# A change to a kernel

A Trainium2 kernel in Tile. Each change is traced through the code before it is run; then its result is given, and at the end why.

## The inputs

From the reference program:

~~~python
D_MODEL = 1024
BATCH = 1
SEQ = 1024
DEPTH = 2
GRID_W = 64
CTX_LEN = 256
EPS = 1e-6
F_GROUPS = 4
F_GROUP_DIM = D_MODEL // 16
F_WIDTH = F_GROUPS * F_GROUP_DIM
M_HEADS = 4
M_HEAD_DIM = 3 * D_MODEL // 32
M_WIDTH = M_HEADS * M_HEAD_DIM
M_CHUNK = 64
K_CONV = 5
A_HEADS = 4
A_NOPE = 64
A_ROPE = 32
A_V = 3 * D_MODEL // 32
A_WIDTH = A_HEADS * A_V
Q_LORA = D_MODEL // 4
KV_LORA = D_MODEL // 8
Q_BLOCK = 128
ROPE_THETA = 10000.0
MLP_HIDDEN = 4 * D_MODEL
IN_WIDTHS = (F_WIDTH, M_WIDTH, M_WIDTH, M_WIDTH, M_WIDTH, 4 * M_HEADS, Q_LORA, KV_LORA, A_ROPE)
IN_WIDTH = F_WIDTH + 4 * M_WIDTH + 4 * M_HEADS + Q_LORA + KV_LORA + A_ROPE
MIX_WIDTH = F_WIDTH + M_WIDTH + A_WIDTH
kernel_name = "hybrid_fourier_mlstm_mla_dit_block"
_drawn_inputs = setup_inputs
def setup_inputs(seed: int = 0) -> dict:
    key = jax.random.key(seed)
    ks = jax.random.split(key, 24)
    nrm = lambda k, shape, s: jax.random.normal(k, shape, jnp.float32) * s
    gain = lambda k, shape: 1.0 + 0.02 * jax.random.normal(k, shape, jnp.float32)
    f_bias = jnp.linspace(3.0, 6.0, M_HEADS, dtype=jnp.float32)
    z = jnp.zeros((M_HEADS,), jnp.float32)
    gate_base = jnp.concatenate([z, f_bias, z, f_bias])
    return {
        "x": nrm(ks[0], (BATCH, SEQ, D_MODEL), 1.0),
        "c": nrm(ks[1], (BATCH, D_MODEL), 1.0),
        "ctx": nrm(ks[2], (BATCH, CTX_LEN, D_MODEL), 1.0),
        "c_ctx": nrm(ks[3], (D_MODEL,), 1.0),
        "w_mod": nrm(ks[4], (DEPTH, D_MODEL, 6 * D_MODEL), 0.5 * D_MODEL ** -0.5),
        "b_mod": nrm(ks[5], (DEPTH, 6 * D_MODEL), 0.01),
        "g_norm1": gain(ks[6], (DEPTH, D_MODEL)),
        "g_norm2": gain(ks[7], (DEPTH, D_MODEL)),
        "w_in": nrm(ks[8], (DEPTH, D_MODEL, IN_WIDTH), D_MODEL ** -0.5),
        "b_gates": gate_base[None, :] + nrm(ks[9], (DEPTH, 4 * M_HEADS), 0.1),
        "conv_qk": nrm(ks[10], (DEPTH, K_CONV, 2 * M_WIDTH), K_CONV ** -0.5),
        "g_mlstm": gain(ks[11], (DEPTH, M_WIDTH)),
        "g_q_norm": gain(ks[12], (DEPTH, Q_LORA)),
        "g_kv_norm": gain(ks[13], (DEPTH, KV_LORA)),
        "w_uq": nrm(ks[14], (DEPTH, Q_LORA, A_HEADS * (A_NOPE + A_ROPE)), Q_LORA ** -0.5),
        "w_ukv": nrm(ks[15], (DEPTH, KV_LORA, A_HEADS * (A_NOPE + A_V)), KV_LORA ** -0.5),
        "w_out": nrm(ks[16], (DEPTH, MIX_WIDTH, D_MODEL), MIX_WIDTH ** -0.5),
        "w_up": nrm(ks[17], (DEPTH, D_MODEL, MLP_HIDDEN), D_MODEL ** -0.5),
        "w_down": nrm(ks[18], (DEPTH, MLP_HIDDEN, D_MODEL), MLP_HIDDEN ** -0.5),
        "g_final": gain(ks[19], (D_MODEL,)),
    }
def setup_inputs(seed=0):
    import zlib
    import numpy as np
    out = dict(_drawn_inputs(seed))
    spreads = {}
    factors = {'ctx': 3.681,
     'g_norm1': 8.0,
     'g_norm2': 4.488,
     'g_mlstm': 8.0,
     'g_q_norm': 8.0,
     'g_kv_norm': 8.0,
     'g_final': 2.858}
    for name, (base, spread) in spreads.items():
        noise = np.random.default_rng([zlib.crc32(name.encode()), seed]).standard_normal(out[name].shape)
        drawn = base * np.exp(spread * noise) if base else spread * noise
        out[name] = __import__('jax').numpy.asarray(drawn.astype(out[name].dtype))
    for name, factor in factors.items():
        out[name] = (out[name] * factor).astype(out[name].dtype)
    return out
~~~

## The kernel

This version passes the check below. Parts that the changes do not touch are left out, as marked.

~~~python
from contextlib import ExitStack
import concourse.bass as bass
import concourse.tile as tile
from concourse import mybir
F32 = mybir.dt.float32
F32R = mybir.dt.float32r
I32 = mybir.dt.int32
AF = mybir.ActivationFunctionType
ALU = mybir.AluOpType
AX = mybir.AxisListType
PSUM = bass.MemoryType.PSUM
D = 1024
NL = 1024
NCX = 256
NT = NL + NCX
EPS = 1e-6
HID = 4096
BLK = [(0, 512, 0), (512, 512, 0), (1024, 256, 1)]
V_C, V_BM, V_G1, V_G2, V_GF, V_CV, V_GM, V_GQ, V_GK, V_BG = 0, 16, 112, 128, 144, 152, 212, 218, 222, 224
NV = 226
C_ID, C_CC, C_SS, C_MK, C_AR, C_RP, C_AC = 0, 128, 256, 384, 640, 1152, 2176
NCST = 2178
BIG = 1e30
RM = (0.5, 0.8)
GR = (2, 0, 2, 2, 2, 1)
RF = 0.18
LT = (3,)
PK0 = (1, 2, 4, 5, 7)
PK1 = (4, 5, 6)
PO = (7, 4, 0, 1, 5, 2, 3, 6)
UA = "GGV"
UL = "GGV"
FA = "V"
LF = "GV"
DA = "GVVV"
DL = "GV"
RQ = "MAAV"
NQ = (3, 8)
GU = 7
SE = ((1, 1), (1, 0))
GL = 100
TQ = 1
LNE = (0, 1)
GN = (2, 2, 2, 2)
GPT = ('VPVP',) * 4
UA0 = (0, 1)
PB = ((1, 4, 2), (2, 3, 2))
PTL = ("VG", "VGG")
TB = 2
O2 = 1
WO = ((), ("p",))
XQ = (0, 1)
KR = ((1, 0), (1, 0))
PSO = "gtm"
AQ = (6, 6, 1, 1)
RL = 5
KO = (2, 3, 4, 5, 6, 7, 0, 1)
XJ = (4, 6)
ML = (1, 1, 1, 1, 0, 1, 0, 1)
def build(tc, A, out, dbg=None):
    nc = tc.nc
    uid = [0]
    def nm(s):
        uid[0] += 1
        return f"{s}_{uid[0]}"
    seen, alias = {}, {}
    def T(pool, shape, dt=F32, tag=None, **kw):
        if tag in alias:
            tag, kw = alias[tag], {}
            if isinstance(tag, tuple):
                pool, tag = tag
        assert kw == seen.setdefault((id(pool), tag), kw) or not kw, tag
        kw = seen[(id(pool), tag)]
        return pool.tile(list(shape), dt, tag=tag, name=nm(tag), **kw)
    keep = []
    class Pools:
        def __init__(self):
            self.l = []
        def __call__(self, name, bufs=1, side="left", space=None):
            kw = dict(name=nm(name), bufs=bufs, reuse_waits="tile")
            if space is not None:
                kw["space"] = space
            else:
                kw["side"] = side
            cm = tc.tile_pool(**kw)
            p = cm.__enter__()
            keep.append(p)
            self.l.append(cm)
            return p
        def close(self):
            for cm in reversed(self.l):
                cm.__exit__(None, None, None)
            self.l = []
    V, S, G, PE = nc.vector, nc.scalar, nc.gpsimd, nc.tensor
    def f32(ap):
        return ap.bitcast(F32)
    dram = Pools()
    dp = dram("dram", space=bass.MemoryType.DRAM)
    def DT(name, shape):
        return T(dp, shape, F32, tag=name)
    cpool = Pools()
    cst = cpool("const")
    ident = T(cst, [128, 128], tag="cst")
    nc.sync.dma_start(ident, A["cst"][:, :128])
    vec = T(cst, [128, NV], tag="vec")
    nc.sync.dma_start(vec, A["vec"])
    ones = T(cst, [128, 128], tag="ones")
    V.memset(ones, 1.0)
    modT = [T(cst, [128, 2, 48], tag=f"mod{l}") for l in range(2)]
    Gm = [[T(cst, [128, 2, 8], tag=f"G{l}{i}") for i in range(2)] for l in range(2)]
# ... lines 111 to 114 left out
    def mm3(ps, lh, ll, rh, rl, first, last, rlast=0):
        PE.matmul(ps, lh, rh, start=first, stop=False)
        if rlast:
            PE.matmul(ps, ll, rh, start=False, stop=False)
            PE.matmul(ps, lh, rl, start=False, stop=last)
            return
        PE.matmul(ps, lh, rl, start=False, stop=False)
        PE.matmul(ps, ll, rh, start=False, stop=last)
    def split(dst, src, hi=None, lo=None):
        (hi or S).activation(dst[0], src, AF.Copy) if (hi is None or hi is S) else hi.tensor_copy(dst[0], src)
        (lo or G).tensor_tensor(dst[1], src, f32(dst[0]), ALU.subtract)
    ring = None
    hk = {}
    def behind(*names):
        st = ExitStack()
        for n in names:
            if n is not None:
                st.enter_context(tc.issue_after(hk[n].ins))
        return st
    NRING = 10
    wcnt = [0, 9]
    def wunit(src, f=None):
        f = T(ring, [128, 512], tag="wf", bufs=3) if f is None else f
        nc.sync.dma_start(f, src)
        r = T(ring, [128, 2, 512], F32R, tag="wr", bufs=NRING)
        wcnt[0] += 1
        split((r[:, 0], r[:, 1]), f, lo=V if wcnt[0] < wcnt[1] and wcnt[0] % 2 else G)
        return r
# ... lines 143 to 157 left out
    def rstd_bcast(ss, n, width, pool, psp, tag, eng=None):
# ... lines 159 to 161 left out
        for t in range(nt):
            hk["sum"] = PE.matmul(pa[:, t:t + 1], ss[:, t * 128:(t + 1) * 128], ones[:, 0:1], start=True, stop=True)
        v = T(pool, [128, 4], tag="rb_v")
        V.tensor_scalar(v[:, :nt], pa[:, :nt], 1.0 / width, EPS, ALU.mult, ALU.add)
        y = T(pool, [128, 4], tag="rb_y")
        rstd_small(y[:, :nt], v[:, :nt], nt, pool, eng=eng)
        pb = pt if n <= 256 else T(psp, [128, 512], tag=tag)
        for t in range(nt):
            hk["R"] = PE.matmul(pb[:, t * 128:(t + 1) * 128], y[:, t:t + 1].to_broadcast([128, 128]), ident, start=True, stop=True)
        return pb
    xs = [DT(f"xs{b}", [128, 8, BLK[b][1]]) for b in range(3)]
    dq = DT("dq", [384, NT])
# ... lines 174 to 186 left out
    def gemv_v(l, tiles, psp, tag, pool, wt):
        ga = T(cst, [128, 2, 48], tag="ga")
        for kh in range(2):
            cb = []
            for w in range(2):
                pc = T(psp, [128, 512], tag=tag)
                for t in range(4):
                    PE.matmul(pc[:, t * 128:(t + 1) * 128], cf[:, 4 * kh + t, w:w + 1].to_broadcast([128, 128]), ident, start=True, stop=True)
                cb.append(pc)
                yield
            for j in tiles:
                f = T(wt[0], [128, 512], tag=wt[1])
                nc.sync.dma_start(f, A["w_mt"][l, j, :, 512 * kh:512 * kh + 512])
                for w in range(2):
                    junk = T(cst, [128, 512], mybir.dt.bfloat16, tag="junk")
                    V.scalar_tensor_tensor(junk, f, 1.0, cb[w], ALU.mult, ALU.mult, accum_out=(ga, modT[l])[kh][:, w, j:j + 1])
                yield
        a, n = tiles[0], len(tiles)
        r = slice(a, a + n)
        m = modT[l][:, :, r]
        V.tensor_tensor(m, m, ga[:, :, r], ALU.add)
        V.tensor_tensor(m, m, vec[:, V_BM + 48 * l + a:V_BM + 48 * l + a + n].unsqueeze(1).to_broadcast([128, 2, n]), ALU.add)
        for i in range(2):
            if 8 + 24 * i in tiles:
                make_G(l, i)
        yield
    def pull(g, n):
        for _ in range(n):
            try:
                next(g)
            except StopIteration:
                return False
        return True
    def make_G(l, i, a=0, b=8):
        for w in range(2):
            sc = modT[l][:, w, 8 + 24 * i + a:8 + 24 * i + b]
            V.scalar_tensor_tensor(Gm[l][i][:, w, a:b], sc, 1.0, vec[:, (V_G1, V_G2)[i] + 8 * l + a:(V_G1, V_G2)[i] + 8 * l + b],
                                   ALU.add, ALU.mult)
    def accum_ss(ss, x, j, pool, n, eng=None):
        if j == 0:
            S.activation(ss[:, :n], x, AF.Square)
        else:
            sq = T(pool, [128, 512], tag="sq")
            S.activation(sq[:, :n], x, AF.Square)
            (eng or G).tensor_tensor(ss[:, :n], ss[:, :n], sq[:, :n], ALU.add)
    def modulate(l, i, b, xt, ss, h, pool, psp, tag):
        n, w = BLK[b][1], BLK[b][2]
        R = rstd_bcast(ss, n, D, pool, psp, tag)
# ... lines 235 to 245 left out
    def open_ring(sd):
        nonlocal ring
        ring = Pools()
        rp = ring("ring", side=sd)
        closer, ring = ring, rp
        return closer
    def open_big(sd, b):
        p = Pools()
        big[b] = p("big", side=sd)
        return p
    def h_tile(b):
        return T(big[b], [128, 2, 8, BLK[b][1]], F32R, tag=f"A{b}")
# ... lines 258 to 261 left out
    def open_ip(sd):
        p = Pools()
        e = p("ev", side=sd)
        w = p("wk", side=sd)
        seen[(id(e), "ev")] = dict(bufs=2)
        seen[(id(w), "gt")] = dict(bufs=2)
        alias["gst"] = alias["vo"] = alias["ev"] = (e, "ev")
        return p, w
# ... lines 270 to 279 left out
    def in_psum(order_="mtg"):
        p = Pools()
        q = {c: p("ps" + c, bufs=4 if c == "m" else 2, space=PSUM) for c in order_}
        return p, q["m"], q["t"], q["g"]
# ... lines 284 to 290 left out
    def load_x(b):
        t0, n, _ = BLK[b]
        if b:
            S.copy(xT[b][:, :, 0:1], modT[0][:, 0, XJ[b - 1]:XJ[b - 1] + 1].unsqueeze(1).to_broadcast([128, 8, 1]))
        for q in range(4):
            nc.sync.dma_start(xT[b][:, 2 * q:2 * q + 2], A["x"][:, 2 * q:2 * q + 2, t0:t0 + n])
# ... lines 297 to 307 left out
        if b == 0:
            R = rstd_bcast(ss[b], n, D, wk, pst, "t", eng=G)
# ... lines 310 to 313 left out
    def unit(l, u, own=None):
        return [wunit(A["w_in"][l, u, :, 2 * q:2 * q + 2, :].rearrange("p k m -> p (k m)"),
                      own[q // 2][:, q % 2] if isinstance(own, list) else xT[1][:, own + q] if own is not None else None).rearrange("p l (k m) -> p l k m", k=2) for q in range(4)]
    def mod0(b, ks):
        n, w = BLK[b][1], BLK[b][2]
        for k in ks:
            x, h = xT[b][:, k], hT[b]
            V.tensor_scalar(x, x, Gm[0][0][:, w, k:k + 1], modT[0][:, w, k:k + 1], ALU.mult, ALU.add)
            split((h[:, 0, k], h[:, 1, k]), x, lo=(G, V)[ML[k]])
# ... lines 323 to 325 left out
    def bcast_c():
        for w in range(2):
            for kh in range(2):
                pc = T(psm, [128, 512], tag="mm")
                for t in range(4):
                    PE.matmul(pc[:, t * 128:(t + 1) * 128], cf[:, 4 * kh + t, w:w + 1].to_broadcast([128, 128]), ident, start=True, stop=True)
                S.copy(cb[:, w, 512 * kh:512 * kh + 512], pc)
    gbuf = T(big[1], [128, 8, 1024], tag="A1")
    gcnt = [0]
    def gemv0(js, low, pat):
        pm = T(psg, [128, 512], tag="gv")
        for i, j in enumerate(js):
            f = gbuf[:, gcnt[0] % 8]
            gcnt[0] += 1
            if pat[i] == "P":
                nc.sync.dma_start(f, A["w_md"][j])
                with tc.high_priority(offset=-low):
                    for k in range(8):
                        PE.matmul(pm[:, 2 * j:2 * j + 2], f[:, k * 128:(k + 1) * 128], cf[:, k], start=k == 0, stop=k == 7)
                m = modT[0][:, :, j]
                V.tensor_tensor(m, pm[:, 2 * j:2 * j + 2], vec[:, V_BM + j:V_BM + j + 1].to_broadcast([128, 2]), ALU.add)
            else:
                nc.sync.dma_start(f, A["w_mt"][0, j])
# ... lines 349 to 372 left out
    for l in range(2):
# ... lines 374 to 384 left out
        def bpull(n):
            with tc.high_priority(offset=0):
                pull(gv, n)
        def fm(r, i, b):
            bpull(rate)
            n = BLK[b][1]
            ps = T(psm, [128, 512], tag="mm")
            sl = slice(i * 128, (i + 1) * 128)
            for k in range(8):
                w_ = r[k // 2]
                mm3(ps[:, :n], w_[:, 0, k % 2, sl], w_[:, 1, k % 2, sl], hT[b][:, 0, k, :], hT[b][:, 1, k, :], k == 0, k == 7, RL & 2)
            return ps
# ... lines 397 to 401 left out
        def fetch():
            if todo:
                ahead.append(unit(l, todo.pop(0)))
        def unit_(pre=True):
            if pre:
                fetch()
            return ahead.pop(0)
        nlow = 0
        def lownorm(r, tiles, b, g, dst):
# ... lines 411 to 423 left out
            R = rstd_bcast(s2, n, 128 * len(tiles), wk, pst, "t", eng=LNE[l] and G)
# ... lines 425 to 500 left out
        V.tensor_scalar(lf, ab, 2.0, None, ALU.add)
        V.reciprocal(lf, lf)
        V.tensor_tensor(ab, ab, lf, ALU.mult)
        zz = T(gp, [104, 128], tag="zz")
# ... lines 505 to 553 left out
        for d in range(2):
            nc.sync.dma_start(mc[64 * d:64 * d + 40, 0:1], dmb[40 * d:40 * d + 40])
            nc.sync.dma_start(mc[64 * d:64 * d + 40, 1:2], dnu[40 * d:40 * d + 40])
        nc.sync.dma_start(decb, ddc.to_broadcast([96, 80]))
        V.tensor_scalar(cm, cm, mc[:, 0:1], None, ALU.max)
        nc.sync.dma_start(dM, cm)
# ... lines 560 to 574 left out
        for n_, ti in enumerate((4, 5, 2, 3, 0, 1)):
            rate = GR[2 + n_ // 2]
            if ti % 2 == 0:
                r = unit_()
                if ti == 0:
                    ps = T(pst, [128, 512], tag="t")
                    for q, src in enumerate((a_, wkr, cm)):
                        PE.transpose(ps[:, 104 * q:104 * q + 104], src, ident[:104, :104])
                    for q, dst in enumerate((aT, wkT, flT)):
                        S.copy(dst, ps[:, 104 * q:104 * q + 104])
# ... lines 585 to 610 left out
        for b in ((0, 2, 1) if ctx_all else (2, 0, 1)):
            v_tiles(r, 1, b)
            p0 = tc.cur_priority
            if b < 2 or ctx_all:
                v_tiles(r1, 2, b)
        pull(gv, 1000)
        gpp.close()
        cv.close()
# ... lines 619 to 629 left out
        kp = mx("kp", side=side)
        atp = mx("at", side=side)
        f0 = mx("f0", side=side)
        psS = mx("psS", bufs=PB[l][0], space=PSUM)
        psV = mx("psV", bufs=1, space=PSUM)
        psM = mx("psM", bufs=PB[l][1], space=PSUM)
        lq = Pools()
        psL = lq("psL", bufs=PB[l][2], space=PSUM)
        def tok(ci):
            return slice(ci * 128, (ci + 1) * 128)
        def fourier(fo):
# ... lines 641 to 648 left out
            CC, SS = cc[:, 0], cc[:, 1]
            for i in range(2):
# ... lines 651 to 653 left out
                yt = T(fo, [128, NT], tag="yt")
                yield
                for (o, N, scl) in ((0, NL, 1.0), (NL, NCX, 2.0))[:2 if ctx_all else 1]:
                    lat = N == NL
                    H = N // 2
# ... lines 659 to 676 left out
                    else:
                        fl = [up, um]
                        sp_ = up[:, H:H + 1]
                    yield
                    ucs = []
                    for src, M in zip(fl, (CC, SS)):
                        ps = T(psL, [128, 512], tag="l")
                        for j in range(H // 128):
                            PE.matmul(ps[:, j * 128:(j + 1) * 128], src[:, j * 128:(j + 1) * 128], M, start=True, stop=True)
                        uc = T(fo, [128, 2, 512], F32R, tag="uc", bufs=2)
                        split((uc[:, 0, :H], uc[:, 1, :H]), ps[:, :H], lo=V)
                        ucs.append(uc)
                    uh = T(fo, [1, 2, 128], F32R, tag="uh")
                    ps = T(psL, [128, 512], tag="l")
                    PE.matmul(ps[0:1, 0:128], sp_, CC, start=True, stop=True)
                    split((uh[:, 0], uh[:, 1]), ps[0:1, :128], lo=V)
                    yield
                    pp = []
                    for q in range(2):
                        pa = T(psL, [128, 512], tag="l")
                        for e in ((1, 0) if lat else (0,)):
# ... lines 698 to 705 left out
                            if special:
                                nr = 256 if lat else H
                                PE.matmul(pa[:, cols], uh[:, 0], ar[:, :nr], start=False, stop=False)
                                PE.matmul(pa[:, cols], uh[:, 1], ar[:, :nr], start=False, stop=True)
                        pp.append(pa)
                    pa, pb = pp
                    bs = T(fo, [128, 512], tag="bs")
                    S.activation(bs[:, :H], pb[:, :H], AF.Copy, scale=scl)
                    fw = yt[:, o:o + H]
                    bw = yt[:, o + H + 1:o + N][:, ::-1]
                    if lat:
                        v2 = lambda a: a.rearrange("p (e r) -> p e r", e=2)
                        V.scalar_tensor_tensor(fw.rearrange("p (r e) -> p e r", e=2), v2(pa), scl, v2(bs), ALU.mult, ALU.subtract)
                        V.scalar_tensor_tensor(bw[:, 0::2], pa[:, 256:512], scl, bs[:, 256:512], ALU.mult, ALU.add)
                        V.scalar_tensor_tensor(bw[:, 1::2], pa[:, 1:256], scl, bs[:, 1:256], ALU.mult, ALU.add)
                    else:
                        V.scalar_tensor_tensor(fw, pa[:, :H], scl, bs[:, :H], ALU.mult, ALU.subtract)
                        V.scalar_tensor_tensor(bw, pa[:, 1:H], scl, bs[:, 1:H], ALU.mult, ALU.add)
                    pc = T(psL, [128, 512], tag="l")
                    nt = 2 if lat else 1
                    for j in range(nt):
                        for hl in range(2):
                            PE.matmul(pc[:, 0:2], ucs[0][:, hl, j * 128:(j + 1) * 128], acol, start=(j + hl == 0), stop=False)
                    for hl in range(2):
                        PE.matmul(pc[:, 0:2], uh[:, hl], acol[0:1, :], start=False, stop=hl == 1)
                    S.activation(yt[:, o + H:o + H + 1], pc[:, 0:1], AF.Copy, scale=scl)
                    yield
                nc.sync.dma_start(dy[sl, :nn], yt[:, :nn])
        def mlstm(mlp_):
            msk = T(mlp_, [128, 2, 128], tag="msk")
            nc.sync.dma_start(msk, A["cst"][:, C_MK:C_MK + 256].rearrange("p (d t) -> p d t", d=2))
            def load_v(ci):
                vc = T(mlp_, [128, 4, 97], tag="vc", bufs=2)
                G.memset(vc[:, :, 96:97], 1.0)
                nc.sync.dma_start(vc[:, :, 0:96], dv[tok(ci), 0:384].rearrange("t (h e) -> t h e", h=4))
                return vc
# ... lines 742 to 744 left out
            for p in range(9):
                for d in range(2):
# ... lines 747 to 751 left out
                    for h in range(4):
                        PE.transpose(ps[:, h * 96:(h + 1) * 96], kc[:, h, :], ident[:96, :96])
                    kt = T(mlp_, [128, 512], tag="tm", bufs=2)
                    S.copy(kt[:, :384], ps[:, :384])
                    wcol = wkT[:, 64 * d + ci:64 * d + ci + 31:10]
                    wv = T(mlp_, [128, 4, 128], tag="Mb", bufs=2)
                    G.tensor_tensor(wv[:, :, :97], vc, wcol.unsqueeze(2).to_broadcast([128, 4, 97]), ALU.mult)
                    pc = T(psL, [128, 512], tag="l")
                    for h in range(4):
                        PE.matmul(pc[:96, h * 97:(h + 1) * 97], kt[:, h * 96:(h + 1) * 96], wv[:, h, :97], start=True, stop=True)
                    C = T(mlp_, [96, 4, 128], tag=("qw", "Wb")[d], bufs=2)
                    pv = pc[:96, :388].rearrange("p (h e) -> p h e", h=4)
                    if p == 0:
                        S.copy(C[:, :, :97], pv)
# ... lines 766 to 770 left out
                    nc.sync.dma_start(dC[d, ci].rearrange("p (h e) -> p h e", h=4), C[:, :, :97])
                    yield
            def tail(ci, hs, mo):
                hsum = hs[0]
# ... lines 775 to 780 left out
                rstd_small(y4, v4, 4, mlp_)
                V.tensor_tensor(hsum, hsum, y4.unsqueeze(2).to_broadcast([128, 4, 96]), ALU.mult)
                hf = hsum.rearrange("p h e -> p (h e)")
                V.scalar_tensor_tensor(mo, mo, 1.0, hf, ALU.add, ALU.mult)
                pt = T(psL, [128, 512], tag="l")
                for i in range(3):
                    PE.transpose(pt[:, i * 128:(i + 1) * 128], mo[:, i * 128:(i + 1) * 128], ident)
                ym = T(mlp_, [128, 3, 128], tag="ym", bufs=2)
                for i in range(3):
# ... lines 790 to 792 left out
            for ci in range(10 if ctx_all else 8):
# ... lines 794 to 801 left out
                for h in range(4):
                    PE.matmul(sp[:, h * 128:(h + 1) * 128], kc[:, h, :], qc[:, h, :], start=True, stop=True)
                ssb = T(mlp_, [128, 512], tag="ssb")
                S.copy(ssb, sp)
                yield
                hs = []
                for d in range(2):
                    Mb = T(mlp_, [128, 4, 128], tag="Mb", bufs=2)
                    Wb = T(mlp_, [96, 4, 128], tag="Wb", bufs=2)
                    for src, dst, np_ in ((dM, Mb, 128), (dW, Wb, 96)):
                        v_ = src[64 * d:64 * d + 40].rearrange("(h c) t -> h c t", h=4)[:, ci, :]
                        nc.sync.dma_start(dst, v_.unsqueeze(0).to_broadcast([np_, 4, 128]))
                    tm = T(mlp_, [128, 4, 128], tag="tm", bufs=2)
                    G.tensor_tensor(tm, msk[:, d].unsqueeze(1).to_broadcast([128, 4, 128]), Mb, ALU.subtract)
                    for h in range(4):
                        col = 64 * d + 10 * h + ci
# ... lines 818 to 820 left out
                    if not first:
                        pi = order[d][order[d].index(ci) - 1]
                        qw = T(mlp_, [96, 4, 128], tag="qw", bufs=2)
                        G.tensor_tensor(qw, qc, Wb, ALU.mult)
                        Cp = T(mlp_, [96, 4, 97], tag="Cp", bufs=2)
                        nc.sync.dma_start(Cp, dC[d, pi].rearrange("p (h e) -> p h e", h=4))
                    po = T(psL, [128, 512], tag="l")
                    for h in range(4):
                        o = po[:, h * 97:(h + 1) * 97]
                        PE.matmul(o, tm[:, h], vc[:, h], start=True, stop=first)
                        if not first:
                            PE.matmul(o, qw[:, h], Cp[:, h], start=False, stop=True)
                    pv = po[:, :388].rearrange("p (h e) -> p h e", h=4)
                    dn = T(mlp_, [128, 4], tag="dn", bufs=2)
                    fl = flT[:, 64 * d + ci:64 * d + ci + 31:10]
                    V.scalar_tensor_tensor(dn, pv[:, :, 96], -1.0, fl, ALU.mult, ALU.max)
                    V.tensor_tensor(dn, pv[:, :, 96], dn, ALU.max)
                    V.reciprocal(dn, dn)
                    hd = T(mlp_, [128, 4, 96], tag=f"hd{d}", bufs=2)
                    V.tensor_tensor(hd, pv[:, :, 0:96], dn.unsqueeze(2).to_broadcast([128, 4, 96]), ALU.mult)
                    hs.append(hd)
                    yield
                    if d == 1 and pend is not None:
                        tail(*pend)
                        yield
                pend = (ci, hs, mo)
            tail(*pend)
            yield
        scale = 96.0 ** -0.5
        rope = T(kp, [128, NL], tag="rope")
        nc.sync.dma_start(rope[64:128], A["cst"][64:128, C_RP:C_RP + NL])
        KT = [T(xp0, [128, 4096], F32R, tag="x0")[:97, :2 * NT].rearrange("p (l t) -> p l t", l=2), T(kp, [97, 2, NT], F32R, tag="KT")]
        Vt = [T(atp, [128, 2, 2, 2, 97], F32R, tag=f"Vt{i}") for i in range(5)]
        Qs, Pr = {}, {}
        def k_rope():
            for i in range(2):
                G.memset(f32(KT[i][96:97, 0]), -1.0)
                G.memset(f32(KT[i][96:97, 1]), 0.0)
            for i in range(5):
                G.memset(f32(Vt[i][:, 0, :, :, 96:97]), 1.0)
                G.memset(f32(Vt[i][:, 1, :, :, 96:97]), 0.0)
            for b in range(3):
                t0, n, w = BLK[b]
                tt = slice(t0, t0 + n)
                kr = krw[64:96, tt]
                if w == 0:
                    kr = T(kp, [96, 512], tag="qf")[64:96, :n]
                    t1 = T(kp, [96, 512], tag="q1")
                    V.tensor_tensor(kr, krw[64:96, tt], rope[64:96, tt], ALU.mult)
                    V.tensor_tensor(t1[64:96, :n], krw[96:128, tt], rope[96:128, tt], ALU.mult)
                    V.tensor_tensor(kr, kr, t1[64:96, :n], ALU.add)
                for i in range(2):
                    split((KT[i][64:96, 0, tt], KT[i][64:96, 1, tt]), kr, lo=(G, V)[KR[l][(2 * b + i) % len(KR[l])]])
        def v_piece(hp, t2):
            ps = T(psM, [128, 512], tag="m")
            cols = slice(256 + 192 * hp, 256 + 192 * hp + 192)
            for i in range(2):
                t = tok(2 * t2 + i)
                mm3(ps[:, 192 * i:192 * i + 192], ckn[:, 0, t], ckn[:, 1, t], wkv[:, 0, cols], wkv[:, 1, cols], True, True)
            v = Vt[t2].rearrange("p l t h e -> p l (t h) e")
            split((v[:, 0, :, 0:96], v[:, 1, :, 0:96]), ps[:, :384].rearrange("p (a e) -> p a e", e=96), lo=V)
        def k_piece(h, b):
            t0, n, w = BLK[b]
            tt = slice(t0, t0 + n)
            ps = T(psM, [128, 512], tag="m")
            cols = slice(64 * h, 64 * h + 64)
            mm3(ps[:64, :n], wkv[:, 0, cols], wkv[:, 1, cols], ckn[:, 0, tt], ckn[:, 1, tt], True, True, RL & 8)
            K = KT[h % 2]
            split((K[0:64, 0, tt], K[0:64, 1, tt]), ps[:64, :n], lo=V)
        def q_piece(h, b):
            t0, n, w = BLK[b]
            tt = slice(t0, t0 + n)
            Q = T(kp, [97, 2, 512], F32R, tag="Q", bufs=3)
            ps = T(psM, [128, 512], tag="m")
            for k in range(2):
                cols = slice(512 * k + 128 * h, 512 * k + 128 * h + 128)
                mm3(ps[:, :n], wq[:, 0, cols], wq[:, 1, cols], cqn[:, 0, k, tt], cqn[:, 1, k, tt], k == 0, k == 1, RL & 8)
            qf = T(kp, [96, 512], tag="qf")
            if w == 0:
                S.copy(qf[:64, :n], ps[:64, :n])
                q1 = T(kp, [96, 512], tag="q1")
                V.tensor_tensor(qf[64:96, :n], ps[64:96, :n], rope[64:96, tt], ALU.mult)
                V.tensor_tensor(q1[64:96, :n], ps[96:128, :n], rope[96:128, tt], ALU.mult)
                V.tensor_tensor(qf[64:96, :n], qf[64:96, :n], q1[64:96, :n], ALU.add)
            else:
                S.copy(qf[:, :n], ps[:96, :n])
            split((Q[:96, 0, :n], Q[:96, 1, :n]), qf[:, :n], lo=G)
            Qs[h, b] = Q
        def max_piece(h, qb, qs, i):
            Q, K = Qs[h, qb], KT[h % 2]
            if (h, qb) not in Pr:
                Pr[h, qb] = T(atp, [128, 4, 4], tag="mx", bufs=2)
            t0, n, _ = BLK[i]
            ps = T(psM, [128, 512], tag="m")
            PE.matmul(ps[:, :n], Q[:96, 0, qs * 128:qs * 128 + 128], K[:96, 0, t0:t0 + n], start=True, stop=True)
            V.tensor_reduce(Pr[h, qb][:, qs, i:i + 1], ps[:, :n], AX.X, ALU.max)
        def max_row(h, qb, kbs):
            Q, nq = Qs[h, qb], BLK[qb][1]
            nt = nq // 128
            m1 = T(atp, [128, 4], tag="m1", bufs=2)
            V.tensor_reduce(m1[:, :nt], Pr[h, qb][:, :nt, kbs[0]:kbs[-1] + 1], AX.X, ALU.max)
            pr = T(psM, [128, 512], tag="m")
            for t in range(nt):
                PE.transpose(pr[0:1, t * 128:(t + 1) * 128], m1[:, t:t + 1], ident)
            split((Q[96:97, 0, :nq], Q[96:97, 1, :nq]), pr[0:1, :nq], lo=V)
        def prepare(h, qb):
            kbs = [0, 1, 2] if qb < 2 else [2]
            r = [lambda: q_piece(h, qb)]
            r += [lambda qs=qs, i=i: max_piece(h, qb, qs, i) for qs in range(BLK[qb][1] // 128) for i in kbs]
            return r + [lambda: max_row(h, qb, kbs)]
        def finish(h, qb, po):
            q0, nq, w = BLK[qb]
            tt = slice(q0, q0 + nq)
            ya = T(atp, [97, 512], tag="ya", bufs=2)
            S.copy(ya[:, :nq], po[:97, :nq])
            V.reciprocal(ya[96:97, :nq], ya[96:97, :nq])
            yield
            pb = T(psM, [128, 512], tag="m")
            PE.matmul(pb[:96, :nq], ones[96:97, :96], ya[96:97, :nq], start=True, stop=True)
            V.tensor_tensor(ya[:96, :nq], ya[:96, :nq], pb[:96, :nq], ALU.mult)
            nc.sync.dma_start(dy[640 + 96 * h:736 + 96 * h, tt], ya[:96, :nq])
        xT, ss, yT, wo = [None] * 3, [None] * 3, [None] * 3, []
        def wtile(src):
            return [wunit(src[:, 512 * q:512 * q + 512]).rearrange("p l (k m) -> p l k m", k=4) for q in range(2)]
        def x_tiles(pool, bs_):
            for b in bs_:
                xT[b] = T(pool, [128, 8, BLK[b][1]], tag=f"x{b}")
                ss[b] = T(pool, [128, BLK[b][1]], tag=f"ss{b}")
        def load_y(b):
            t0, n, w = BLK[b]
            yT[b] = h_tile(b)
            for k in KO:
                yf = T(wk, [128, 512], tag=("yf", "yf2")[k % 2])
                nc.sync.dma_start(yf[:, :n], dy[k * 128:(k + 1) * 128, t0:t0 + n])
                split((yT[b][:, 0, k], yT[b][:, 1, k]), yf[:, :n], lo=V)
        def out_tile(j, b):
            t0, n, w = BLK[b]
            r = wo[j]
            xo = T(wk, [128, 512], tag="xo", bufs=2)
            nc.sync.dma_start(xo[:, :n], xs[b][:, j] if l else A["x"][:, j, t0:t0 + n])
            ps = T(psm, [128, 512], tag="mm")
            for k in KO:
                mm3(ps[:, :n], r[k // 4][:, 0, k % 4], r[k // 4][:, 1, k % 4], yT[b][:, 0, k], yT[b][:, 1, k], k == KO[0], k == KO[-1], RL & 4)
            V.scalar_tensor_tensor(xT[b][:, j], ps[:, :n], modT[l][:, w, 16 + j:17 + j], xo[:, :n], ALU.mult, ALU.add)
            accum_ss(ss[b], xT[b][:, j], j, wk, n)
            (nc.sync, nc.scalar)[XQ[l] if b == 0 else 0].dma_start(xs[b][:, j], xT[b][:, j])
        mlq = Pools()
        gm_ = mlstm(mlq("ml", side=other))
        bg = [k_rope] + [lambda b=b: k_piece(0, b) for b in (2, 0, 1)] + prepare(0, 0) + [lambda t=t: v_piece(0, t) for t in range(5)]
        p1 = tc.cur_priority - p0
        for f_ in bg:
            with tc.high_priority(offset=p1):
                pull(gm_, 1)
                f_()
        fq = None
        steps = [10 if qb < 2 else 2 for _, qb in blocks]
        tot = sum(steps[:-1])
        def side_work():
            nonlocal fq, mlq
            if mlq is not None:
                quota["m"] += quota["rm"]
                while quota["m"] >= 1:
                    quota["m"] -= 1
                    if not pull(gm_, 1):
                        mlq.close()
                        mlq = None
                        fq = Pools()
                        quota["g"] = fourier(fq("fo", side=other))
                        break
            elif quota["g"] is not None:
                quota["f"] += quota["rf"]
                while quota["f"] >= 1:
                    quota["f"] -= 1
                    if not pull(quota["g"], 1):
                        quota["g"] = None
                        break
        nm_ = 18 + 4 * (10 if ctx_all else 8) - len(bg) + 1
        nf_ = (7 if ctx_all else 4) * 2 + 1
        quota = dict(m=0.0, f=0.0, g=None, rm=nm_ / (tot * RM[l]), rf=nf_ / (tot * RF))
        ending = None
        for bi, (h, qb) in enumerate(blocks):
            q0, nq, w = BLK[qb]
            kts = list(range(10)) if w == 0 else [8, 9]
            bg = []
            if qb == 0:
                for b in border[1:]:
                    bg += prepare(h, b)
            elif qb == 1 and h < 3:
                bg = [lambda b=b: k_piece(h + 1, b) for b in range(3)] + prepare(h + 1, 0)
            lastb = bi == len(blocks) - 1
            if lastb:
                while mlq is not None or quota["g"] is not None:
                    side_work()
                fq.close()
                lq.close()
                ap_.close()
                rings = [open_big(other, 0), open_ring(other)] + [open_big(other, b) for b in border[1:-1]]
                alias.update(yf=(kp, "q1"), yf2=(kp, "qf"), xo=(kp, "Q"), sq=(kp, "rope"))
                wk = atp
                pm0 = Pools()
                psm = pm0("psm0", bufs=2, space=PSUM)
                x_tiles(xp0, (0,))
            Q, K = Qs[h, qb], KT[h % 2]
            po = T(psV, [128, 512], tag="v")
            if ending is not None:
                bg.insert(0, lambda e=ending: pull(e, 2))
            nbg = len(bg)
            for i, kt in enumerate(kts):
                ps = T(psS, [128, 512], tag="s")
                mm3(ps[:, :nq], K[:, 0, tok(kt)], K[:, 1, tok(kt)], Q[:, 0, :nq], Q[:, 1, :nq], True, True)
                pf = T(atp, [128, 512], tag="P", bufs=3)
                S.activation(pf[:, :nq], ps[:, :nq], AF.Exp, scale=scale)
                PT = T(atp, [128, 2, 512], F32R, tag="PT", bufs=5)
                split((PT[:, 0, :nq], PT[:, 1, :nq]), pf[:, :nq], lo=G if PTL[l][kt % len(PTL[l])] == "G" else V)
                v = Vt[kt // 2]
                mm3(po[:97, :nq], v[:, 0, kt % 2, h % 2], v[:, 1, kt % 2, h % 2], PT[:, 0, :nq], PT[:, 1, :nq], i == 0, i == len(kts) - 1, RL & 1)
                if h == 1 and qb == 1 and kt % 2:
                    v_piece(1, kt // 2)
                while bg and len(bg) > nbg * (len(kts) - 1 - i) / len(kts):
                    bg.pop(0)()
                if not lastb:
                    side_work()
                elif i == 0:
                    wo.append(wtile(A["w_out"][l, 0]))
                    for b in border[:-1]:
                        load_y(b)
                elif i in (1, 3, 5, 7):
                    wo.append(wtile(A["w_out"][l, len(wo)]))
                    if i in LT:
                        out_tile(LT.index(i), 0)
            ending = finish(h, qb, po)
            pull(ending, 1)
        pull(ending, 2)
        for j in range(len(LT), 5):
            out_tile(j, 0)
        pm0.close()
        alias.clear()
        mx.close()
        rings.append(open_big(other, 1))
        xpp = Pools()
        xp = xpp("x12", side=side)
        x_tiles(xp, (1, 2)[:nb - 1])
        xpool = (xp0, xp, xp)
        mp = Pools()
        wk = mp("wk", side=side)
        for t_, n_ in (("c", 4 if ctx_all else 5), ("r2", 2), ("p", 3 if ctx_all else 9)):
            seen[(id(wk), t_)] = dict(bufs=n_)
        for t_ in WO[l]:
            T(wk, [128, 1024] if t_ == "r2" else [128, 512] if t_ == "p" else [128, 2, 512], tag=t_)
        alias.update(xo="r2", yf="c", yf2="c", sq="p")
        psm = mp("psm", bufs=6, space=PSUM)
        pst = mp("pst", bufs=2, space=PSUM)
        def lo_(pat, c=[0]):
            c[0] += 1
            return G if pat[c[0] % len(pat)] == "G" else V
        def raw(l_, i_, b, h=None, R=None):
            n, w = BLK[b][1:]
            R = rstd_bcast(ss[b], n, D, wk, pst, "t") if R is None else R
            for k in (0, 4, 1, 5, 2, 6, 3, 7):
                x = xT[b][:, k]
                hk["raw"] = V.scalar_tensor_tensor(x, x, Gm[l_][i_][:, w, k:k + 1], R[:, :n], ALU.mult, ALU.mult)
                sh = modT[l_][:, w, 24 * i_ + k:24 * i_ + k + 1]
                S.activation(x, x, AF.Identity, bias=sh)
                if h is not None:
                    split((h[:, 0, k], h[:, 1, k]), x, lo=lo_(LF))
                yield k
        def form(b):
            h = h_tile(b)
            for k in raw(l, 1, b):
                split((h[:, 0, k], h[:, 1, k]), xT[b][:, k], lo=lo_(LF))
            return h
        for b in border[1:]:
            if b == 1:
                load_y(b)
            for j in range(5):
                out_tile(j, b)
        for j in range(5, 8):
            wo.append(wtile(A["w_out"][l, j]))
        hf = {}
        for b in border:
            for j in range(5, 8):
                out_tile(j, b)
            if b != 1:
                hf[b] = form(b)
        NPR = HID // 256
        da = DT(f"da{l}", [4, NPR, 128, 512])
        dac = DT(f"dac{l}", [NPR, 128, 512])
        dp1 = DT(f"dp1{l}", [NPR, 128, 512])
        H = {"A11": [(hf[0][:, 0, k], hf[0][:, 1, k]) for k in range(4)], "A12": [(hf[0][:, 0, k], hf[0][:, 1, k]) for k in range(4, 8)]}
        cslot, rslot, nslot = [None], [None], [0, 0]
        def ctile():
            i = nslot[0] = (nslot[0] + 1) % len(cslot)
            return T(wk, [128, 2, 512], F32R, tag="c") if cslot[i] is None else cslot[i]
        def rtile():
            i = nslot[1] = (nslot[1] + 1) % len(rslot)
            return T(wk, [128, 1024], tag="r2") if rslot[i] is None else rslot[i]
        def csplit(src, pat, c=None):
            c = ctile() if c is None else c
            split((c[:, 0], c[:, 1]), src, lo=lo_(pat))
            return c
        def prod(ps, c, h, first, last, n=512):
            for k in range(4):
                sl = slice(128 * k, 128 * k + 128)
                mm3(ps, c[:, 0, sl], c[:, 1, sl], h[k][0][:, :n], h[k][1][:, :n], first and k == 0, last and k == 3)
        def relu2(dst, src, mode):
            if mode == "A":
                S.activation(dst, src, AF.Relu)
                S.activation(dst, dst, AF.Square)
            elif mode == "V":
                V.scalar_tensor_tensor(dst, src, 0.0, src, ALU.max, ALU.mult)
            else:
                S.activation(dst, src, AF.Relu)
                V.scalar_tensor_tensor(dst, src, 0.0, dst, ALU.max, ALU.mult)
        def P_(tag="p"):
            return T(*((wk, [128, 512]) if tag == "p" else (ring, [128, 512])), tag=tag)
        p1s = {}
        def mmt():
            return T(psm, [128, 512], tag="mm")
        def up_pair(p, a, b):
            add = lambda *x: lo_(UA).tensor_tensor(*x)
            ra = rtile()
            nc.sync.dma_start(ra, A["w_up"][l, 2 * p])
            cxa = a and ctx_all
            if b or cxa:
                rb = rtile()
                nc.sync.dma_start(rb, A["w_up"][l, 2 * p + 1])
                B12, B22 = rb[:, :512], rb[:, 512:]
            B11, B21 = ra[:, :512], ra[:, 512:]
            cx = [(hf[2][:, 0, k], hf[2][:, 1, k]) for k in range(8)] if cxa else None
            def out_(x, blk, mode):
                relu2(x, x, mode)
                nc.sync.dma_start(da[blk, p], x)
            def pr_(c, h):
                ps = mmt()
                prod(ps, c, H[h], True, True)
                return ps
            if a:
                c11 = csplit(B11, UL)
                ps = pr_(c11, "A11")
                p1s[p] = P_()
                S.copy(p1s[p], ps)
                if not b and ctx_all:
                    nc.sync.dma_start(dp1[p], p1s[p])
                if cxa:
                    psc = mmt()
                    prod(psc[:, :256], c11, cx[:4], True, False, 256)
                c21 = csplit(B21, UL)
                ps = pr_(c21, "A12")
# ... lines 1169 to 1171 left out
                if cxa:
                    prod(psc[:, :256], c21, cx[4:], False, True, 256)
                    c12 = csplit(B12, UL)
            if b and not a and ctx_all:
# ... lines 1176 to 1202 left out
            if cxa:
                prod(psc[:, 256:], c12, cx[:4], True, False, 256)
                prod(psc[:, 256:], c22, cx[4:], False, True, 256)
                xc = P_("wf")
                relu2(xc, psc, "M")
                nc.sync.dma_start(dac[p], xc)
        Q = NQ[l]
        up_pair(0, True, False)
        h2 = h_tile(1)
        sw = [T(ring, [128, 2, 512], F32R, tag="wr") for _ in range(10)]
        s4 = T(xp, [128, 2, 2, 512], F32R, tag="x2") if ctx_all else T(wk, [128, 2, 2, 512], F32R, tag="s4")
        sw += [s4[:, 0], s4[:, 1]]
        pr = lambda t: (t[:, 0], t[:, 1])
        H["S2"] = [(h2[:, 0, k], h2[:, 1, k]) for k in range(4)]
        H["A22"] = [(h2[:, 0, k], h2[:, 1, k]) for k in range(4, 8)]
        H["S3"], H["S1"], H["S4"] = ([pr(t) for t in sw[i:i + 4]] for i in (0, 4, 8))
        nq_ = 1
        for k in raw(l, 1, 1):
# ... lines 1221 to 1223 left out
            r11, r12, r21, r22 = xT[0][:, i], xT[0][:, k], xT[1][:, i], xT[1][:, k]
            add = lambda *x: lo_(FA).tensor_tensor(*x)
            split(H["A22"][i], r22, lo=lo_(LF))
            add(r22, r21, r22, ALU.add)
# ... lines 1228 to 1233 left out
            split(H["S4"][i], r12, lo=lo_(LF))
            while nq_ < 1 + (Q - 1) * (i + 1) / 4 and nq_ < Q:
                up_pair(nq_, True, False)
                nq_ += 1
        x0c = T(xp0, [128, 4, 2, 512], F32R, tag="x0")
# ... lines 1239 to 1242 left out
        def later():
            yield from gemv_v(1, range(48), pst, "t", wk, (ring, "wf"))
        gv = later() if l == 0 else iter(())
        for p in range(NPR):
            up_pair(p, p >= Q, True)
            pull(gv, GU)
        pull(gv, 1000)
        T4K = [128, 2, 512]
        A0t = T(big[0], [128, 4, 4, 512], tag="A0")
# ... lines 1252 to 1255 left out
        BL = [[r2t[0], r2t[1]]] + [[A0t[:, i, 0:2], A0t[:, i, 2:4]] for i in range(4)] + [[wrt[2 * i], wrt[2 * i + 1]] for i in range(5)]
# ... lines 1257 to 1270 left out
        def cAt(src):
            nc_[0] += 1
            return csplit(src, DL, cA[nc_[0] % len(cA)])
        def cBt(src):
            nc_[1] += 1
            return csplit(src, DL, cB[nc_[1] % len(cB)])
# ... lines 1277 to 1280 left out
        def gains(b, j):
            return modT[l][:, BLK[b][2], 40 + j:41 + j]
        def put(b, j, src, sq=None, eng=None):
            xj = xT[b][:, j]
            V.scalar_tensor_tensor(xj, src, gains(b, j), xj, ALU.mult, ALU.add)
            if sq is not None:
                if nss[b] == 0:
                    S.activation(ss[b], xj, AF.Square)
                else:
                    S.activation(sq, xj, AF.Square)
                    (eng or G).tensor_tensor(ss[b], ss[b], sq, ALU.add)
                nss[b] += 1
        wdn = A["w_dn"][l].rearrange("(p h) q t -> p h q t", h=2)
        NCH = NPR // 4
# ... lines 1295 to 1304 left out
        def load(c, n_):
            for i in range(2):
                ps_ = slice(4 * c + 2 * i, 4 * c + 2 * i + 2)
                if n_[0] == "A":
                    src = da[{"A11": 0, "A12": 1, "A21": 2, "A22": 3}[n_], ps_]
                else:
                    src = wdn[ps_, int(n_[1]) - 1, :, 512 * (int(n_[2]) - 1):512 * int(n_[2])]
                nc.sync.dma_start(where[n_][i], src.rearrange("p q t -> q p t"))
        def comb(d, x, op, y):
            for i in range(2):
                lo_(DA).tensor_tensor(where[d][i], where[x][i], where[y][i], op)
        def run(ps, an, bn, after=None, frm=1):
            for k in range(4):
                a_ = cAt(blk[an][k])
                b_ = cBt(blk[bn][k])
                for j in range(4):
                    sl = slice(128 * j, 128 * j + 128)
                    with behind(after if 4 * k + j >= frm else None):
                        mm3(ps[j], b_[:, 0, sl], b_[:, 1, sl], a_[:, 0], a_[:, 1], k == 0, k == 3)
# ... lines 1324 to 1337 left out
        def finish_(b, lastc):
# ... lines 1339 to 1347 left out
            R = rstd_bcast(ss[b], n, D, wk, pst, "t")
# ... lines 1349 to 1359 left out
        for c in range(NCH):
# ... lines 1361 to 1371 left out
            for o_ in ["P1x", "P2y", "P6x", "P7y", "P5x", "P4y", "P3x"] if not ctx_all and c < O2 else orders[lastc]:
# ... lines 1373 to 1448 left out
                elif o_ == "P4" and last and lastc:
# ... lines 1450 to 1472 left out
                    for th in range(2):
                        tl = slice(256 * th, 256 * th + 256)
                        R = Rh[th]
# ... lines 1476 to 1495 left out
                elif o_ == "e1" and not last:
                    nc.sync.dma_start(xs[1], xT[1])
                    late.append(lambda: [0 for k in raw(1, 0, 1, h=hT[1], R=R1[0])])
                else:
                    if o_ == "e0" and not last:
# ... lines 1501 to 1516 left out
def host_arrays(inputs):
# ... lines 1518 to 1520 left out
    A = {"x": np.ascontiguousarray(np.concatenate([g["x"][0], g["ctx"][0]]).reshape(NT, 8, 128).transpose(2, 1, 0))}
    A["w_md"] = np.ascontiguousarray(g["w_mod"][0, :, :2048].reshape(8, 128, 16, 128).transpose(2, 1, 0, 3)).reshape(16, 128, 1024)
    A["w_mt"] = np.ascontiguousarray(g["w_mod"].transpose(0, 2, 1)).reshape(2, 48, 128, 1024)
    kr = np.arange(2192, 2224)
    partner = lambda i: i.reshape(2, 2, 8)[:, ::-1].reshape(-1)
    R = lambda a, b: np.arange(a, b)
    cols = [np.concatenate([R(1792, 1808), np.resize(R(1792, 1808), 48), kr, partner(kr), R(2064, 2192)]), R(1808, 2064)]
# ... lines 1528 to 1541 left out
    v = np.zeros((128, NV), f)
    col = lambda a: np.asarray(a).reshape(-1, 128).T
    v[:, V_C:V_C + 8] = col(g["c"][0])
    v[:, V_C + 8:V_C + 16] = col(g["c_ctx"])
# ... lines 1546 to 1574 left out
    n = np.arange(256)
    an = lambda k: 2 * np.pi * ((n[:, None] * k[None]) % 1024) / 1024
    t = np.stack([fn(an(2 * n + e)) for fn in (np.cos, np.sin) for e in range(2)]).astype(f) / f(256)
    t[3, 0] = (1 - 2 * (n % 2)) / 256.0
# ... lines 1579 to 1582 left out
def make(A, dbg=None):
    import concourse.bacc as _bacc
    nc = _bacc.Bacc("TRN2", target_bir_lowering=False, num_devices=1)
    aps = {}
    for name, a in A.items():
        aps[name] = nc.dram_tensor(f"in_{name}", a.shape, mybir.dt.from_np(a.dtype), kind="ExternalInput").ap()
    o = nc.dram_tensor("out_0", (128, 8, 1024), F32, kind="ExternalOutput").ap()
    with tile.TileContext(nc, schedule_with_timeline_sim=True) as tc:
        build(tc, aps, o, dbg)
    return nc
def kernel(**inputs):
    from concourse.bass_utils import run_bass_kernel_spmd
    A = host_arrays(inputs)
    nc = make(A)
    r = run_bass_kernel_spmd(nc, [{f"in_{k}": v for k, v in A.items()}], core_ids=[0])
    import numpy as np
    return np.ascontiguousarray(r.results[0]["out_0"].transpose(2, 1, 0)).reshape(1, 1024, 1024)
~~~

## The check

Each version is built for the chip and then run in the instruction-level simulator with its race detector on. The run must end, and the outputs must be finite and agree with the reference within bounds. A version can fail by a data race, a semaphore race, a deadlock, NaN or inf, wrong values, a read of memory that it has not written, or a refusal by the build. The simulator fills memory that was never written with NaN and refuses most reads of bytes that still belong to an earlier tile. Tile gives a tile its slot at its first write; tiles of one tag take their slots in the order in which the code first writes them, while other ready work may be reordered; a deadlock over slots is found when the kernel is built.

## Change 1, to the kernel above

~~~diff
--- before.py
+++ after.py
@@ -933,10 +933,17 @@
             tt = slice(q0, q0 + nq)
             ya = T(atp, [97, 512], tag="ya", bufs=2)
             S.copy(ya[:, :nq], po[:97, :nq])
-            V.reciprocal(ya[96:97, :nq], ya[96:97, :nq])
+            yield
+            nqt = nq // 128
+            pc = T(psM, [128, 512], tag="m")
+            for t in range(nqt):
+                PE.matmul(pc[:, t:t + 1], ya[96:97, t * 128:t * 128 + 128], ones[96:97, 0:1], start=True, stop=True)
+            rc = T(atp, [128, 4], tag="rc", bufs=2)
+            V.reciprocal(rc[:, :nqt], pc[:, :nqt])
             yield
             pb = T(psM, [128, 512], tag="m")
-            PE.matmul(pb[:96, :nq], ones[96:97, :96], ya[96:97, :nq], start=True, stop=True)
+            for t in range(nqt):
+                PE.matmul(pb[:96, t * 128:t * 128 + 128], rc[:, t:t + 1].to_broadcast([128, 96]), ident, start=True, stop=True)
             V.tensor_tensor(ya[:96, :nq], ya[:96, :nq], pb[:96, :nq], ALU.mult)
             nc.sync.dma_start(dy[640 + 96 * h:736 + 96 * h, tt], ya[:96, :nq])
         xT, ss, yT, wo = [None] * 3, [None] * 3, [None] * 3, []
@@ -1023,7 +1030,7 @@
             Q, K = Qs[h, qb], KT[h % 2]
             po = T(psV, [128, 512], tag="v")
             if ending is not None:
-                bg.insert(0, lambda e=ending: pull(e, 2))
+                bg[0:0] = [lambda e=ending: pull(e, 1), lambda e=ending: pull(e, 1)]
             nbg = len(bg)
             for i, kt in enumerate(kts):
                 ps = T(psS, [128, 512], tag="s")
@@ -1041,6 +1048,8 @@
                 if not lastb:
                     side_work()
                 elif i == 0:
+                    while bg:
+                        bg.pop(0)()
                     wo.append(wtile(A["w_out"][l, 0]))
                     for b in border[:-1]:
                         load_y(b)
@@ -1050,7 +1059,7 @@
                         out_tile(LT.index(i), 0)
             ending = finish(h, qb, po)
             pull(ending, 1)
-        pull(ending, 2)
+        pull(ending, 3)
         for j in range(len(LT), 5):
             out_tile(j, 0)
         pm0.close()
~~~

### Trace

1. The hunks, in order.
- Hunk 1, `finish`: the in-place `V.reciprocal` on `ya[96:97]` goes. A first `yield` follows the copy into `ya`. Then come a new PSUM tile `pc` (psM, tag "m"), `nqt` matmuls with one output column each, a new SBUF tile `rc` ([128, 4], atp, bufs=2) and a reciprocal `pc` to `rc`. After the second `yield`, `pb` is filled by `nqt` matmuls against `ident`.
- Hunk 2: the single `pull(e, 2)` at the head of `bg` becomes two `pull(e, 1)`.
- Hunk 3: in the last block at `i == 0`, `bg` is drained before `wtile` and `load_y`.
- Hunk 4: the closing `pull(ending, 2)` becomes `pull(ending, 3)`.

2. Values of `pc`. The matmul computes lhsT.T @ rhs. lhsT is `ya[96:97, t*128:t*128+128]`, shape [1, 128], and rhs is `ones[96:97, 0:1]`, shape [1, 1]. The output is [128, 1], so `pc[m, t] = ya[96, 128t+m]`, the softmax denominator of query 128t+m. For nq=512, t runs 0 to 3; for nq=256, t runs 0 and 1. Row 96 of `ya` is written by `S.copy(ya[:, :nq], po[:97, :nq])` and `ones` by `V.memset(ones, 1.0)` on all 128 partitions.

3. Are these operands legal? Both are fp32 in SBUF and both start at partition 96. The Trainium skill's page "TensorE: Matmul & The Clock Gate" says the row tile position comes from where both operands start, at 0, 32, 64 or 96, and the column position from the output start. Here the row is 96 and the column is 0. One row at 96 with 128 output columns lies inside the array.

4. Do the four `start=True` matmuls spoil each other in one bank? The Trainium skill's page "PSUM — Partial Sum Buffer" states that such a matmul clears the written-bits of the bank but leaves the data. Each column is a complete group with `start=True, stop=True`, so columns 0 to 3 keep their values. The same page warns of two row tiles writing one bank. All writes to `pc` come from row tile 96, and all writes to `pb` from the full array, and the two are separate tiles.

5. `V.reciprocal(rc[:, :nqt], pc[:, :nqt])` reads only written columns and has one PSUM input. The denominator is a sum of exp((score minus the approximate row maximum) times `scale`), with its largest term close to 1, so the result is finite.

6. Values of `pb`. lhsT is `rc[:, t:t+1].to_broadcast([128, 96])`, so lhsT[k, m] = rc[k, t]. With `ident` as rhs, out[m, n] = rc[n, t] for m below 96, the reciprocal for query 128t+n. Columns 0 to nq-1 are all written, and `V.tensor_tensor(ya[:96, :nq], ya[:96, :nq], pb[:96, :nq], ALU.mult)` reads exactly those. The operand is a [128, 96] SBUF view with step 0 in the free dimension and the partition in dim 0; M=96 matches `pb[:96]`. The product equals the old one.

7. Generator count. `finish` now has three sections: A up to the first `yield`, B up to the second, C to the end. `pull(ending, 1)` after the kt loop runs A. The first lambda runs B. The second runs C and meets StopIteration, by which time the DMA into `dy` is traced. After the last block, `pull(ending, 3)` runs B, then C, and returns False on its second call to `next`.

8. Does `bg` always empty? The loop is `while bg and len(bg) > nbg * (len(kts) - 1 - i) / len(kts)`. At the last i the bound is 0, so everything is popped.
- qb=0, ten kts, nbg at least 16: i=0 pops while len > 0.9·nbg, which is at least two entries, so B and C both run.
- A two-kt context block with nbg=2: i=0 has bound 1 and pops B; i=1 pops C.
- qb=1, h<3: nbg = 3+14+2 = 19, bound 17.1 at i=0, so B and C run.
In each case C is traced before the next `finish` call.

9. Is `dy` written before `load_y` reads it? In the last block nbg=2. With ten kts, i=0 has bound 1.8 and pops only B. `load_y` reads every row block of `dy` for blocks `border[:-1]`, including rows 640+96·3 up to 1024 that C of the previous block writes. Without more, the read would be traced ahead of the write. The added `while bg: bg.pop(0)()` runs C first and closes this. The last block's own C runs at `pull(ending, 3)`, ahead of `load_y(1)`. The lines defining `blocks` and `border` are left out.

10. Does the shifted pacing of `bg` disturb other readers? One extra entry changes when items pop, not their order. `k_piece(h + 1, b)` writes `KT[(h+1) % 2]`, while the current block reads `KT[h % 2]`. `v_piece(1, kt // 2)` stands in the kt loop and is untouched. `Q` and its row 96 for the next block are complete by the last i, as step 8 shows.

11. Slots of tag "m". `PB[l][1]` gives 4 and 3 slots, so the pool does not grow. `pc` is written and fully read inside B, and `pb` inside C; neither is held across a `yield`. Every reader of an "m" tile is traced before the next "m" tile is written, so slot waits point backwards only. `pc` needs `ya`, whose copy is traced earlier and also frees the single `psV` slot. No cycle forms.

12. Slots of `ya` and `rc`. Each has two slots. Block n's `ya` is released after C, traced early in block n+1, before A of block n+1 writes the other slot. `rc` lives from B to C. From the last block on, `wk = atp` with aliases `yf`, `yf2`, `xo`, `sq`; none is named "rc". The alias `xo` shares "Q", which `finish` does not touch.

13. Neighbours and removed waits. The new reciprocal has a single input, so it is not the two-SBUF-input, different-quadrant case. Tile derives the read-after-write waits `ya` to PE, `pc` to V, `rc` to PE. The removed reciprocal took away its own dependency on the copy and the old `pb` matmul's dependency on it. No manual semaphore is involved.

14. Space. `rc` holds 16 bytes per partition per slot, two slots before padding. The total cannot be formed from the printed lines.

15. Weighing. No fault was found. The riskiest access is `load_y` reading `dy` in the last block, closed by `while bg: bg.pop(0)()`. The smaller risks are a build refusal of the one-column matmul at row 96 or SBUF overflow from `rc`; no printed line points to either. The version is expected to pass.

Verdict before the run: it passes the check (chance of passing: 85 in 100).

### Result

The version passed the check. It also gave the right result on a Trainium2 chip.

## Why change 1 passed

A near version produced NaN or inf:

~~~text
NonfiniteError: dy_29_91 has 24576 nan elements, 75%
~~~

From that version to this one:

~~~diff
--- before.py
+++ after.py
@@ -1049,4 +1049,6 @@
                     side_work()
                 elif i == 0:
+                    while bg:
+                        bg.pop(0)()
                     wo.append(wtile(A["w_out"][l, 0]))
                     for b in border[:-1]:
~~~

The change adds a second `yield` to `finish`, so its last section, ending in the `dma_start` into `dy[640 + 96 * h:736 + 96 * h, tt]`, becomes the second entry of `bg`. In a last block of ten kts `bg` holds only these two entries; at `i == 0` the bound is 2·9/10 = 1.8 and only the first is popped. `load_y(b)` follows in the same trip. The rule comes from the code and Tile's tracing: dependencies follow program order, so a read traced before its write gets no wait for that write. `while bg: bg.pop(0)()` traces the store first.

The near version lacks those two lines. Its message counts 24576 NaN, 75% of a view of `dy`: 96 × 256 of 128 × 256. With h=3 the store covers rows 928 to 1023, which is 96 of the 128 rows that `load_y` reads at k=7, over 256 columns, the width of block 2. The message does not name the pair, so this match is likely. In the earlier kernel one `pull(e, 2)` entry had bound 0.9 and ran the store before `load_y`. On a chip the near version would likely read stale DRAM (not run).

The trace in hindsight. The forecast was right. Step 9 decided it: it computed the bound 1.8, saw that `load_y` would be traced ahead of the store into `dy`, and closed it with `while bg: bg.pop(0)()`. Step 9 rested on left-out lines for `blocks` and `border`, and step 8 took its cases from the printed branches on `qb` and `h`; step 14 could not form the space total. The passing build settles the doubts in step 15 about the one-column matmul at row 96 and the space for `rc`. The chip run gave the right result with the step-0 `rc` operand of step 6.

To carry over. When a `yield` is added to a generator that is pulled from a paced work list, recount on which trip its final store is traced, and check that the store is traced before every load of the bytes it writes, the last block included.
